# A change to a kernel

A Trainium2 kernel in Tile. Each change is traced through the code before it is run; then its result is given, and at the end why.

## The inputs

From the reference program:

~~~python
D_MODEL = 1024
BATCH = 1
SEQ = 512
DEPTH = 2
N_MIXERS = 4
HEAD_DIM = 64
N_HEADS_GROUP = D_MODEL // (N_MIXERS * HEAD_DIM)
GROUP_WIDTH = N_HEADS_GROUP * HEAD_DIM
MIX_WIDTH = N_MIXERS * GROUP_WIDTH
Q_BLK = 128
GRID_W = 64
NA_ROWS = 8
NA_COLS = 16
DIFF_QK_DIM = HEAD_DIM // 2
DIL_PATTERNS = ((128, 1), (512, 4), (2048, 16))
MLA_Q_RANK = D_MODEL // 4
MLA_KV_RANK = D_MODEL // 8
MLA_NOPE = HEAD_DIM
MLA_ROPE = HEAD_DIM // 2
MLA_V = HEAD_DIM
ROPE_THETA = 10000.0
T5_BUCKETS = 32
T5_MAX_DIST = 1024
T5_HEADS = 2 * N_HEADS_GROUP
D_FF = ((8 * D_MODEL + 3 * 256 - 1) // (3 * 256)) * 256
IN_WIDTH = 9 * GROUP_WIDTH + MLA_Q_RANK + MLA_KV_RANK + MLA_ROPE
EPS = 1e-6
kernel_name = 'hybrid_parallel_heads_encoder'
_drawn_inputs = setup_inputs
def setup_inputs(seed: int = 0) -> dict:
    key = jax.random.key(seed)
    ks = jax.random.split(key, 17)
    H = N_HEADS_GROUP
    def nrm(k, shape, scale):
        return jax.random.normal(k, shape, jnp.float32) * scale
    return {
        'x': nrm(ks[0], (BATCH, SEQ, D_MODEL), 1.0),
        'attn_norm': 1.0 + nrm(ks[1], (DEPTH, D_MODEL), 0.05),
        'w_in': nrm(ks[2], (DEPTH, D_MODEL, IN_WIDTH), D_MODEL ** -0.5),
        'na_rpb': nrm(ks[3], (DEPTH, H, 2 * NA_ROWS - 1, 2 * NA_COLS - 1), 0.1),
        'diff_lambda': nrm(ks[4], (DEPTH, 4, DIFF_QK_DIM), 0.1),
        'diff_subln': 1.0 + nrm(ks[5], (DEPTH, HEAD_DIM), 0.05),
        'mla_q_norm': 1.0 + nrm(ks[6], (DEPTH, MLA_Q_RANK), 0.05),
        'w_uq': nrm(ks[7], (DEPTH, MLA_Q_RANK, H * (MLA_NOPE + MLA_ROPE)), MLA_Q_RANK ** -0.5),
        'mla_kv_norm': 1.0 + nrm(ks[8], (DEPTH, MLA_KV_RANK), 0.05),
        'w_ukv': nrm(ks[9], (DEPTH, MLA_KV_RANK, H * (MLA_NOPE + MLA_V)), MLA_KV_RANK ** -0.5),
        't5_table': nrm(ks[10], (T5_BUCKETS, T5_HEADS), 0.1),
        'w_o': nrm(ks[11], (DEPTH, MIX_WIDTH, D_MODEL), MIX_WIDTH ** -0.5),
        'ffn_norm': 1.0 + nrm(ks[12], (DEPTH, D_MODEL), 0.05),
        'w_gate': nrm(ks[13], (DEPTH, D_MODEL, D_FF), D_MODEL ** -0.5),
        'w_up': nrm(ks[14], (DEPTH, D_MODEL, D_FF), D_MODEL ** -0.5),
        'w_down': nrm(ks[15], (DEPTH, D_FF, D_MODEL), D_FF ** -0.5),
        'final_norm': 1.0 + nrm(ks[16], (D_MODEL,), 0.05),
    }
def setup_inputs(seed=0):
    import zlib
    import numpy as np
    out = dict(_drawn_inputs(seed))
    spreads = {}
    factors = {'na_rpb': 5.962, 'mla_q_norm': 8.0, 'mla_kv_norm': 8.0}
    for name, (base, spread) in spreads.items():
        noise = np.random.default_rng([zlib.crc32(name.encode()), seed]).standard_normal(out[name].shape)
        drawn = base * np.exp(spread * noise) if base else spread * noise
        out[name] = __import__('jax').numpy.asarray(drawn.astype(out[name].dtype))
    for name, factor in factors.items():
        out[name] = (out[name] * factor).astype(out[name].dtype)
    return out
~~~

## The kernel

This version passes the check below. Parts that the changes do not touch are left out, as marked.

~~~python
import math
from contextlib import ExitStack
import numpy as np
import concourse.bass as bass
import concourse.tile as tile
from concourse import mybir
from concourse.masks import make_identity
from concourse._compat import with_exitstack
F32 = mybir.dt.float32
F32R = mybir.dt.float32r
AF = mybir.ActivationFunctionType
ALU = mybir.AluOpType
AX = mybir.AxisListType
PSUM = bass.MemoryType.PSUM
P = 128
D = 1024
S = 512
NL = 2
KD = D // P
DFF = 2816
KF = DFF // P
EPS = 1e-6
# ... lines 23 to 36 stand in the diff
    cst = pool("cst")
    wts = pool("wts")
# ... lines 39 to 47 stand in the diff
        made = {}
        def at(k):
            if k // 2 not in made:
                made[k // 2] = wide(f"x{nm}{k // 2}")
            return made[k // 2][:, k % 2, :]
        return at
    x = res_tiles("in")
    for k in range(KD):
        nc.sync.dma_start(x(k), xT[:, k, :])
    gn = cst.tile([P, G_N], F32, name="gn")
    nc.sync.dma_start(gn, gains)
    ident = cst.tile([P, P], F32, name="ident")
    make_identity(nc, ident)
    ones = cst.tile([P, P], F32, name="ones")
    nc.vector.memset(ones, 1.0)
    mhalf = cst.tile([P, 8], F32, name="mhalf")
    nc.vector.memset(mhalf, -0.5)
    hblk = cst.tile([P, 2], F32, name="hblk")
# ... lines 66 to 68 left out
    def slab(src, n, lo_eng, nm):
        raw = wts.tile([P, SLAB], F32, tag="raw", name=f"raw_{nm}", bufs=3)
        nc.sync.dma_start(raw[:, :n], src)
        hi = wts.tile([P, SLAB], F32R, tag="whi", name=f"whi_{nm}", bufs=2)
        lo = wts.tile([P, SLAB], F32R, tag="wlo", name=f"wlo_{nm}", bufs=2)
        nc.scalar.copy(hi[:, :n], raw[:, :n])
        step = 512 if lo_eng is nc.gpsimd else SLAB
        for c in range(0, n, step):
            c = slice(c, min(n, c + step))
            lo_eng.tensor_tensor(lo[:, c], raw[:, c], hi[:, c].bitcast(F32), op=ALU.subtract)
        return hi, lo
    def split(hi, lo, src, hi_eng=None):
        nc.scalar.copy(hi, src)
        nc.vector.tensor_tensor(lo, src, hi.bitcast(F32), op=ALU.subtract)
    def dense(pt, w, xs, wcol, first=True, last=True, n=None):
        whi, wlo = w
        nk = len(xs)
        for k in range(nk):
            nc.tensor.matmul(pt, whi[:, k, wcol], xs[k][:, 0, :], start=first and k == 0, stop=False)
            nc.tensor.matmul(pt, whi[:, k, wcol], xs[k][:, 1, :], start=False, stop=False)
        for k in range(nk):
            nc.tensor.matmul(pt, wlo[:, k, wcol], xs[k][:, 0, :], start=False, stop=last and k == nk - 1)
    def norm_inputs(x, gcol, nm):
        hs = []
        acc = cst.tile([P, S], F32, tag="ssq", name=f"ssq_{nm}", bufs=1)
# ... lines 94 to 100 left out
        for k in range(KD):
            if k == 0:
                nc.scalar.activation(acc, x(k), AF.Square)
            else:
                sq = cst.tile([P, S], F32, tag="sq", name=f"sq_{nm}{k}", bufs=2)
# ... lines 106 to 108 left out
    def inv_rms(sums, n, nm):
        pt = stat_bank(f"ms_{nm}")
        for c in range(4):
            for i, t in enumerate(sums):
                nc.tensor.matmul(pt[:, c : c + 1], t[:, c * P : (c + 1) * P], ones[:, :1],
                                 start=i == 0, stop=i == len(sums) - 1)
        col = cst.tile([P, 4], F32, tag="col", name=f"col_{nm}", bufs=4)
        nc.vector.tensor_scalar(col, pt[:, :4], 1.0 / n, EPS, op0=ALU.mult, op1=ALU.add)
        r = cst.tile([P, 4], F32, tag="rcol", name=f"rcol_{nm}", bufs=4)
        nc.gpsimd.tensor_tensor(r, col, mhalf[:, :4], op=ALU.pow)
        dg = cst.tile([P, 4, P], F32, tag="sq", name=f"dg_{nm}", bufs=2)
        nc.vector.tensor_tensor(dg, ident.unsqueeze(1).to_broadcast([P, 4, P]),
                                r.unsqueeze(2).to_broadcast([P, 4, P]), op=ALU.mult)
        pb = stat_bank(f"bc_{nm}")
        nc.tensor.matmul(pb, ones, dg.rearrange("p a b -> p (a b)"), start=True, stop=True)
        bc = cst.tile([P, S], F32, tag="bc", name=f"bc_{nm}", bufs=3)
        nc.scalar.copy(bc, pb)
        return r, bc
# ... lines 127 to 129 left out
        t = wts.tile([P, SLAB], F32, tag="raw", name=f"raw_sel{i}", bufs=3)
# ... lines 131 to 134 left out
    def spread(pt, s, order, src):
        step, off = ((128, 64), (160, 32))[order]
        w = selr[order]
        nc.tensor.matmul(pt, w[:, step * s + off : step * s + off + P], src[:, 0, :], start=True, stop=False)
        nc.tensor.matmul(pt, w[:, step * s : step * s + P], src[:, 1, :], start=False, stop=True)
# ... lines 140 to 145 left out
    oh = wts.tile([32, SLAB], F32, tag="raw", name="oh", bufs=3)
    nc.sync.dma_start(oh, onehot)
    cr = wts.tile([8, SLAB], F32, tag="raw", name="cr", bufs=3)
# ... lines 149 to 152 left out
        pt = acc_bank(f"t5_{i}")
        c = slice(i * 512, (i + 1) * 512)
        nc.tensor.matmul(pt[:8], tab, oh[:, c], start=True, stop=True)
        tbs = cst.tile([8, 512], F32, tag="sq", name=f"tbs{i}", bufs=2)
# ... lines 157 to 161 left out
    for l in range(NL):
        init = 0.8 - 0.6 * math.exp(-0.3 * l)
        sm = cst.tile([P, 2], F32, name=f"lsum{l}")
# ... lines 165 to 174 left out
    def attention(l, xsrc, x, hs, ssq, pl):
        r_col, r_bc = inv_rms([ssq], D, f"at{l}")
        wi = lambda i: w_in[l, i]
        k8 = lambda w, c: tuple(t.rearrange("p (k c) -> p k c", c=c) for t in w)
        ALL = slice(0, P)
        def st_tile(nm):
            return pl.tile([P, 2, S], F32R, tag="st", name=f"{nm}_{l}", bufs=NST)
        def in_tile(i, nm):
            w = k8(slab(wi(i), SLAB, nc.gpsimd, f"{nm}{l}"), P)
            pt = acc_bank(f"ip_{nm}{l}")
            dense(pt, w, hs, ALL)
            return pt
        def tmp(nm):
            return pl.tile([P, S], F32, tag="qf", name=f"{nm}_{l}", bufs=4)
        def pair_q(qf, nm):
            q = st_tile(f"qs_{nm}")
            nc.scalar.copy(q[0:64, 0, :], qf[0:64])
            nc.scalar.copy(q[64:128, 1, :], qf[64:128])
            nc.vector.tensor_tensor(q[64:128, 0, :], qf[0:64], q[0:64, 0, :].bitcast(F32), op=ALU.subtract)
            nc.vector.tensor_tensor(q[0:64, 1, :], qf[64:128], q[64:128, 1, :].bitcast(F32), op=ALU.subtract)
            return q
        def pair_k(kf, nm):
            ks = []
            for h in range(2):
                k = st_tile(f"ks_{nm}{h}")
                a, b = slice(64 * h, 64 * h + 64), slice(64 - 64 * h, 128 - 64 * h)
                nc.scalar.copy(k[a, 0, :], kf[a])
                nc.scalar.copy(k[b, 0, :], kf[a])
                nc.vector.tensor_tensor(k[a, 1, :], kf[a], k[a, 0, :].bitcast(F32), op=ALU.subtract)
                nc.gpsimd.tensor_tensor(k[b, 1, :], kf[a], k[a, 0, :].bitcast(F32), op=ALU.subtract)
                ks.append(k)
            return ks
        def scaled(pt, sc, bc, nm):
            t = tmp(nm)
            nc.vector.scalar_tensor_tensor(t, pt, sc, bc, op0=ALU.mult, op1=ALU.mult)
            return t
        def v_tokens(lhs, rhs, nk, col, nm):
            vh = pl.tile([P, 4, 256], F32R, tag="v", name=f"vh_{nm}{l}", bufs=4)
            vl = pl.tile([P, 4, 256], F32R, tag="v", name=f"vl_{nm}{l}", bufs=4)
# ... lines 214 to 228 left out
        def in_values(i, nm):
            wa = k8(slab(wi(i), SLAB, nc.gpsimd, f"v{nm}a{l}"), 256)
            wb = k8(slab(wi(i + 1), SLAB, nc.gpsimd, f"v{nm}b{l}"), 256)
            rhs = lambda k: tuple(t[:, k % 4, :] for t in (wa if k < 4 else wb))
            return v_tokens(hs, rhs, KD, r_col, nm)
        mix = {}
        def mix_tile(m, p):
            mix[m, p] = pl.tile([P, 2, S], F32R, tag="mix", name=f"mix{m}{p}_{l}", bufs=4)
            return mix[m, p]
        def soft(sc, bias, n, nm):
# ... lines 239 to 241 left out
            if bias is None:
                nc.vector.tensor_reduce(mx, sc, axis=AX.X, op=ALU.min)
                src = sc
            else:
                src = e[:, :n]
                nc.vector.tensor_tensor_reduce(out=src, in0=sc, in1=bias, scale=1.0, scalar=BIG,
                                               op0=ALU.add, op1=ALU.min, accum_out=mx)
            nc.scalar.activation(e[:, :n], src, AF.Exp, bias=mx, scale=-1.0, accum_out=den)
# ... lines 250 to 252 left out
        def score_bank(nm):
            return ps.tile([P, 512], F32, tag="sc", name=f"sc_{nm}", bufs=2)
        def transposed(e, dst, lo, pos):
            tp = ps.tile([P, 512], F32, tag="tp", name="tp", bufs=2)
            for j in range(4):
                nc.tensor.transpose(tp[:, j * P : (j + 1) * P], e[:, j * P : (j + 1) * P], ident)
            tv = tp.rearrange("p (j q) -> p j q", j=4)
            nc.scalar.copy(dst[:, :, pos], tv)
            nc.vector.tensor_tensor(lo[:, :, pos], tv, dst[:, :, pos].bitcast(F32), op=ALU.subtract)
        def attend(unit, v, m, p, fin):
            vh, vl = v
            for hh in range(2):
                nm = f"{m}{p}{hh}{l}"
                pv = ps.tile([P, 512], F32, tag="pv", name=f"pv_{nm}", bufs=1)
                for qp in range(2):
                    th = pl.tile([P, 4, 256], F32R, tag="PT", name=f"th_{nm}{qp}", bufs=4)
                    tl = pl.tile([P, 4, 256], F32R, tag="PT", name=f"tl_{nm}{qp}", bufs=4)
                    for qq in range(2):
                        e = unit(hh, 2 * qp + qq, f"{nm}{qp}{qq}")
                        transposed(e, th, tl, slice(qq * P, (qq + 1) * P))
                    o = pv[:, qp * 256 : (qp + 1) * 256]
                    vs = slice(p * P, (p + 1) * P)
                    for j in range(4):
# ... lines 276 to 282 stand in the diff
                r = slice(64 * hh, 64 * hh + 64)
                split(mt[r, 0, :], mt[r, 1, :], pv[r])
            return fin
        def rope_tile(nm):
# ... lines 287 to 314 stand in the diff
            nc.vector.tensor_tensor(ka[:32], ka[:32], r_bc[:32], op=ALU.mult)
            kr = pl.tile([P, S], F32R, tag="kr", name=f"krs_{l}", bufs=1)
            nc.scalar.copy(kr[0:32], ka[0:32])
# ... lines 318 to 394 stand in the diff
            def unit(hh, qb, nm):
                if hh not in tt:
                    tt[hh] = t5_tile(4 + 2 * p + hh)
                sc = score_bank(nm)
                t = slice(qb * P, (qb + 1) * P)
                nc.tensor.matmul(sc, q[:, hh, t], k[hh][:, 0, :], start=True, stop=False)
                nc.tensor.matmul(sc, q[:, hh, t], k[hh][:, 1, :], start=False, stop=True)
# ... lines 402 to 430 stand in the diff
                    tt[hh] = t5_tile(2 * p + hh)
                t = slice(qb * P, (qb + 1) * P)
# ... lines 433 to 439 stand in the diff
                nc.vector.tensor_scalar(e1, e1, r1, nlam[l], op0=ALU.mult, op1=ALU.mult)
                nc.vector.scalar_tensor_tensor(e0, e0, r0, e1, op0=ALU.mult, op1=ALU.add)
                return e0
# ... lines 443 to 449 stand in the diff
            for c in range(4):
                nc.tensor.matmul(pt[:, 2 * c : 2 * c + 2], sq[:, c * P : (c + 1) * P], hblk, start=True, stop=True)
            col = pl.tile([P, 8], F32, tag="bcol", name=f"obc{p}_{l}", bufs=2)
            nc.vector.tensor_scalar(col, pt[:, :8], 1.0 / 64, EPS, op0=ALU.mult, op1=ALU.add)
            rc = pl.tile([P, 8], F32, tag="bcol", name=f"obr{p}_{l}", bufs=2)
            nc.gpsimd.tensor_tensor(rc, col, mhalf, op=ALU.pow)
            rs = cst.tile([P, 8, 64], F32, tag="sq", name=f"obw{p}_{l}", bufs=2)
            nc.vector.tensor_copy(rs, rc.unsqueeze(2).to_broadcast([P, 8, 64]))
            pb = stat_bank(f"obb{p}{l}")
# ... lines 459 to 462 left out
            nc.vector.scalar_tensor_tensor(of, of, subg[:, l : l + 1], pb, op0=ALU.mult, op1=ALU.mult)
            mt = mix_tile(1, p)
            split(mt[:, 0, :], mt[:, 1, :], of)
# ... lines 466 to 473 left out
        def a_bias():
            raw = wts.tile([P, 4, 144], F32, tag="raw", name=f"nar_{l}", bufs=3)
            a = na_in[l]
            for h in range(4):
                nc.sync.dma_start(raw[:, h, :], bass.AP(tensor=a.tensor, offset=a.offset + 272 * h,
                                                        ap=[[1, P], [1, 144]]))
            bi = pl.tile([P, 4, 2, P], F32, tag="st", name=f"nabi_{l}", bufs=NST)
            for s in range(2):
                nc.vector.tensor_tensor(bi[:, :, s, :], nmask[:, s, :].unsqueeze(1).to_broadcast([P, 4, P]),
                                        raw[:, :, 143 - 16 * s : 15 - 16 * s if s == 0 else None : -1], op=ALU.subtract)
            rw = wts.tile([P, 4, 8, 24], F32, tag="raw", name=f"naw_{l}", bufs=3)
            a = na_ed[l]
            for r in range(8):
                nc.sync.dma_start(
                    rw[16 * r : 16 * r + 16].rearrange("p h a b -> p h (a b)"),
                    bass.AP(tensor=a.tensor, offset=a.offset + 24 * (7 - r), ap=[[4 * 368, 16], [368, 4], [1, 192]]))
            be = pl.tile([P, 4, 2, P], F32, tag="st", name=f"nabe_{l}", bufs=NST)
            for s in range(2):
# ... lines 492 to 521 stand in the diff
            bi, be = bias
            mt = mix_tile(0, p)
            place = [(0, 0), (3, 0), (0, 1), (1, 0), (1, 1), (2, 0), (2, 1), (3, 1)]
            for hh in range(2):
                nm = f"0{p}{hh}{l}"
                kk = k[hh].rearrange("p t (r j i) -> p t j r i", r=8, j=4)
                ee = []
                for b2 in range(2):
                    sc = score_bank(f"{nm}{b2}")
                    e2 = pl.tile([P, S], F32, tag="E", name=f"e_{nm}{b2}", bufs=4)
                    for bb in range(2):
                        b = 2 * b2 + bb
                        c = slice(bb * 256, (bb + 1) * 256)
                        jj = slice(b, b + 2) if b < 3 else slice(0, 4, 3)
                        lhs = q[:, hh, b * P : (b + 1) * P]
                        nc.tensor.matmul(sc[:, c], lhs, kk[:, 0, jj], start=True, stop=False)
                        nc.tensor.matmul(sc[:, c], lhs, kk[:, 1, jj], start=False, stop=True)
# ... lines 539 to 541 left out
                        bt = (bi if b < 3 else be)[:, 2 * p + hh].rearrange("p s k -> p (s k)")
                        nc.vector.tensor_tensor_reduce(out=e2[:, c], in0=sc[:, c], in1=bt, scale=1.0, scalar=BIG,
                                                       op0=ALU.add, op1=ALU.min, accum_out=mx)
                        nc.scalar.activation(e2[:, c], e2[:, c], AF.Exp, bias=mx, scale=-1.0, accum_out=den)
                        nc.vector.reciprocal(rd, den)
                        nc.vector.tensor_scalar(e2[:, c], e2[:, c], rd, None, op0=ALU.mult)
                    ee.append(e2)
                th = pl.tile([P, 8, P], F32R, tag="PT", name=f"th_{nm}", bufs=4)
                tl = pl.tile([P, 8, P], F32R, tag="PT", name=f"tl_{nm}", bufs=4)
                for g in range(2):
                    tp = ps.tile([P, 512], F32, tag="tp", name=f"tp_{nm}{g}", bufs=2)
                    for u in range(4):
                        b, s = place[4 * g + u]
                        c0 = (b % 2) * 256 + s * P
                        nc.tensor.transpose(tp[:, u * P : (u + 1) * P], ee[b // 2][:, c0 : c0 + P], ident)
                    split(th[:, 4 * g : 4 * g + 4, :].rearrange("p a b -> p (a b)"),
                          tl[:, 4 * g : 4 * g + 4, :].rearrange("p a b -> p (a b)"), tp)
                pv = ps.tile([P, 512], F32, tag="pv", name=f"pv_{nm}", bufs=1)
                pvb = pv.rearrange("p (b q) -> p b q", b=4)
                vs = slice(p * P, (p + 1) * P)
                outs = {0: slice(0, 4, 3), 1: slice(0, 2), 2: slice(1, 3), 3: slice(2, 4)}
                for n, j in enumerate((0, 2, 1, 3)):
                    o = pvb[:, outs[j], :]
                    ms = ((vh, th), (vh, tl), (vl, th))
                    for i, (vv, pp) in enumerate(ms):
                        nc.tensor.matmul(o, vv[:, j, vs], pp[:, 2 * j : 2 * j + 2, :],
                                         start=n == 0 and i == 0, stop=n == 3 and i == 2,
                                         skip_group_check=True)
# ... lines 570 to 611 stand in the diff
        for m in range(KF):
            pts = []
            for j in range(2):
                w = slab(w_gu[l, m, j], SLAB, nc.vector, f"gu{m}{j}{l}")
                w = tuple(t.rearrange("p (k c) -> p k c", c=P) for t in w)
                pt = acc_bank(f"gu{m}{j}{l}")
                dense(pt, w, hs, slice(0, P))
                pts.append(pt)
            t = lambda n: pl.tile([P, S], F32, tag=n, name=f"{n}{m}_{l}", bufs=2)
            g, u, th = t("g"), t("u"), t("th")
            nc.vector.tensor_tensor(g, pts[0], r_bc, op=ALU.mult)
            nc.scalar.activation(th, g, AF.Tanh, scale=0.5)
            nc.vector.scalar_tensor_tensor(u, pts[1], 0.5, r_bc, op0=ALU.mult, op1=ALU.mult)
            nc.vector.scalar_tensor_tensor(th, th, 1.0, g, op0=ALU.add, op1=ALU.mult)
            nc.gpsimd.tensor_tensor(u, u, th, op=ALU.mult)
            a = pl.tile([P, 2, S], F32R, tag="act", name=f"act{m}_{l}", bufs=KF)
            split(a[:, 0, :], a[:, 1, :], u)
            act.append(a)
        for m in range(KD):
            pt = acc_bank(f"dn{m}{l}")
            for i, k0 in enumerate(range(0, KF, 8)):
                n = min(8, KF - k0)
                w = slab(w_dn[l, m][:, k0 * P : (k0 + n) * P], n * P, nc.vector, f"dn{m}{i}{l}")
                w = tuple(t.rearrange("p (k c) -> p k c", c=P) for t in w)
                dense(pt, w, act[k0 : k0 + n], slice(0, P), first=k0 == 0, last=k0 + n == KF)
            nc.vector.tensor_tensor(x(m), x(m), pt, op=ALU.add)
            if l + 1 < NL:
                nc.sync.dma_start(xd[:, m, :], x(m))
    subg = cst.tile([P, NL], F32, name="subg")
    for l in range(NL):
        nc.vector.tensor_scalar(subg[:, l : l + 1], gn[:, G_SUB + l : G_SUB + l + 1],
                                1.0 - (0.8 - 0.6 * math.exp(-0.3 * l)), None, op0=ALU.mult)
    for l in range(NL):
# ... lines 645 to 647 left out
        with tc.tile_pool(name=f"att{l}", bufs=1) as pl:
            attention(l, xd if l else xT, x, hs, ssq, pl)
        hs, ssq = norm_inputs(x, G_FFN + KD * l, f"f{l}")
        with tc.tile_pool(name=f"ffn{l}", bufs=1) as pl:
            ffn(l, x, hs, ssq, pl)
    acc = cst.tile([P, S], F32, tag="ssq", name="ssq_fin", bufs=1)
    for k in range(KD):
        if k == 0:
            nc.scalar.activation(acc, x(k), AF.Square)
        else:
            sq = cst.tile([P, S], F32, tag="sq", name=f"sq_fin{k}", bufs=2)
            nc.scalar.activation(sq, x(k), AF.Square)
            nc.vector.tensor_tensor(acc, acc, sq, op=ALU.add)
    _, bc = inv_rms([acc], D, "fin")
# ... lines 662 to 671 left out
def _layout(i):
# ... lines 673 to 675 left out
    o["xT"] = a["x"][0].T.reshape(KD, P, S).transpose(1, 0, 2)
    cols = lambda v: v.reshape(-1, P).T
    o["gains"] = np.concatenate(
        [cols(a["attn_norm"]), cols(a["ffn_norm"]), cols(a["final_norm"]), cols(a["mla_q_norm"]),
         cols(a["mla_kv_norm"]), np.concatenate([a["diff_subln"].T] * 2, 0)], 1)
    o["lamv"] = a["diff_lambda"].reshape(NL, 4, 32)
    wi, kr = [], []
    half = np.concatenate([np.arange(16, 32), np.arange(16)])
    for l in range(NL):
        w = a["w_in"][l]
        g = lambda j, n=256: w[:, 256 * j : 256 * j + n]
        sl = [_tiles(g(9), P), _tiles(w[:, 2560:2688], P)]
        for q, k, v in ((6, 7, 8), (3, 4, 5)):
            vv = g(v)
            sl.append(np.stack([_tiles(vv[s : s + 512], 256)[0] for s in (0, 512)]))
            tq, tk = _tiles(g(q), P), _tiles(g(k), P)
            sl.append(np.stack([tq[0], tk[0], tq[1], tk[1]]))
        sl.append(_tiles(g(2), P))
        tq, tk = _tiles(g(0), P), _tiles(g(1), P)
        sl.append(np.stack([tq[0], tk[0], tq[1], tk[1]]))
        wi.append(np.concatenate(sl, 0))
        r = w[:, 2688:2720]
        kr.append(_tiles(np.concatenate([r, r[:, half]], 1), 64)[0])
    o["w_in"] = np.stack(wi)
    o["w_kr"] = np.stack(kr)
    uq, ukv, wo, gu, dn = [], [], [], [], []
    for l in range(NL):
        w = a["w_uq"][l].reshape(256, 4, 96)
        w = np.concatenate([w[:, :, :64].reshape(256, 256), w[:, :, 64:].reshape(256, 128),
                            w[:, :, 64:][:, :, half].reshape(256, 128)], 1)
# ... lines 706 to 716 stand in the diff
    o["na_in"] = np.concatenate([np.zeros((NL, 4, 16), f), rp[..., 7:23].reshape(NL, 4, 240),
                                 np.zeros((NL, 4, 16), f)], 2)[..., ::-1]
    z = np.zeros((NL, 4, 15, 1), f)
    sides = [np.concatenate([rp[..., 8:31], z], 3).reshape(NL, 4, 360),
             np.concatenate([rp[..., 0:23], z], 3).reshape(NL, 4, 360)]
    ed = []
    for t in sides:
        for c in range(8):
            n = 7 - c
            ed.append(np.concatenate([t[..., n:], np.zeros((NL, 4, n + 8), f)], 2))
    o["na_ed"] = np.stack(ed, 1)
    d = 511 - np.arange(SLAB)
    oh = np.zeros((32, SLAB), f)
    oh[_bucket(d), np.arange(SLAB)] = 1.0
# ... lines 731 to 734 left out
    o["crow"] = np.concatenate([np.zeros((4, SLAB), f), np.tile(row, (4, 1))], 0)
    inv = np.power(f(10000.0), -np.arange(16, dtype=f) / f(16))
    ang = np.arange(S, dtype=f)[:, None] * inv[None, :]
    cos, sin = np.cos(ang).T.astype(f), np.sin(ang).T.astype(f)
    o["rope"] = np.stack([np.tile(np.concatenate([cos, cos], 0), (4, 1)),
# ... lines 740 to 744 left out
            s[32 * q + m, c + m] = 1.0
    o["sel"] = s
    i1 = np.arange(P) % 16
    mk = np.zeros((P, 2, P), f)
    mk[:, 0] = np.where(i1[None, :] >= i1[:, None], 0, BIG)
    mk[:, 1] = np.where(i1[None, :] < i1[:, None], 0, BIG)
    o["na_mask"] = mk
# ... lines 752 to 758 stand in the diff
    from concourse.bass_utils import run_bass_kernel_spmd as _run
    nc = _bacc.Bacc("TRN2", target_bir_lowering=False, num_devices=1)
    data = _layout(inputs)
    arrays, args = {}, []
    for name in _INS:
        a = data[name]
# ... lines 765 to 771 stand in the diff
    return np.ascontiguousarray(got.transpose(1, 0, 2).reshape(D, S).T)[None]
~~~

## The check

Each version is built for the chip and then run in the instruction-level simulator with its race detector on. The run must end, and the outputs must be finite and agree with the reference within bounds. A version can fail by a data race, a semaphore race, a deadlock, NaN or inf, wrong values, a read of memory that it has not written, or a refusal by the build. The simulator fills memory that was never written with NaN and refuses most reads of bytes that still belong to an earlier tile. Tile gives a tile its slot at its first write; tiles of one tag take their slots in the order in which the code first writes them, while other ready work may be reordered; a deadlock over slots is found when the kernel is built.

## Change 1, to the kernel above

~~~diff
--- before.py
+++ after.py
@@ -23,14 +23,14 @@
 BIG = 3.0e38
 SLAB = 1024
 SEL0, SEL1 = 576, 640
+TCKW = dict(schedule_with_timeline_sim=True)
 NST = 9
-TCKW = dict(schedule_with_timeline_sim=True)
 G_ATT, G_FFN, G_FIN, G_MQ, G_MKV, G_SUB = 0, 16, 32, 40, 44, 46
 G_N = 48
 IN_D, IN_C, IN_B, IN_A = 0, 3, 9, 15
 N_IN = 21
 @with_exitstack
-def tile_encoder(ctx, tc, xT, gains, lamv, w_in, w_kr, w_uq, w_ukv, w_o, w_gu, w_dn,
+def tile_encoder(ctx, tc, xT, gains, lamv, w_in, w_kr, w_uq, w_ukv, w_o0, w_o1, w_o2, w_gu, w_dn,
                  t5, na_in, na_ed, onehot, crow, rope, sel, na_mask, na_emask, out):
     nc = tc.nc
     pool = lambda name, **k: ctx.enter_context(tc.tile_pool(name=name, bufs=1, **k))
@@ -39,9 +39,9 @@
     ps = pool("ps", space=PSUM)
     drm = pool("drm", space=bass.MemoryType.DRAM)
     def acc_bank(nm):
-        return ps.tile([P, 512], F32, tag="acc", name=nm, bufs=3)
+        return ps.tile([P, 512], F32, tag="acc", name=nm, bufs=2)
     def stat_bank(nm):
-        return ps.tile([P, 512], F32, tag="tp", name=nm, bufs=2)
+        return ps.tile([P, 512], F32, tag="sm", name=nm, bufs=1)
     def wide(nm, dt=F32):
         return cst.tile([P, 2, S], dt, tag="h", name=nm, bufs=12)
     def res_tiles(nm):
@@ -276,7 +276,9 @@
                         nc.tensor.matmul(o, vh[:, j, vs], th[:, j, :], start=j == 0, stop=False)
                         nc.tensor.matmul(o, vh[:, j, vs], tl[:, j, :], start=False, stop=False)
                         nc.tensor.matmul(o, vl[:, j, vs], th[:, j, :], start=False, stop=j == 3)
-                fin(hh, pv)
+                    if qp == 1:
+                        fin(hh, pv)
+                    yield
         def plain_fin(m, p):
             mt = mix_tile(m, p)
             def fin(hh, pv):
@@ -287,28 +289,28 @@
             t = wts.tile([P, 2, S], F32, tag="raw", name=f"rope{nm}_{l}", bufs=3)
             nc.sync.dma_start(t, rope)
             return t
-        def d_inputs():
-            sums, cqs = [], []
-            for i in range(2):
-                pt = in_tile(IN_D + i, f"cq{i}")
-                cqf = pl.tile([P, S], F32, tag="qf", name=f"cq{i}_{l}", bufs=4)
-                nc.vector.tensor_tensor(cqf, pt, r_bc, op=ALU.mult)
-                sq = cst.tile([P, S], F32, tag="sq", name=f"cqs{i}_{l}", bufs=2)
-                nc.scalar.activation(sq, cqf, AF.Square)
-                sums.append(sq)
-                cqs.append(cqf)
-            pt = in_tile(IN_D + 2, "ckv")
-            ckf = pl.tile([P, S], F32, tag="qf", name=f"ckv_{l}", bufs=4)
-            nc.vector.tensor_tensor(ckf, pt, r_bc, op=ALU.mult)
-            sq = cst.tile([P, S], F32, tag="sq", name=f"cks_{l}", bufs=2)
-            nc.scalar.activation(sq, ckf, AF.Square)
-            _, fq = inv_rms(sums, 256, f"q{l}")
+        def d_latent(i, nm):
+            pt = in_tile(IN_D + i, nm)
+            f = tmp(nm)
+            nc.vector.tensor_tensor(f, pt, r_bc, op=ALU.mult)
+            return f
+        def d_square(f, nm):
+            sq = cst.tile([P, S], F32, tag="sq", name=f"{nm}_{l}", bufs=2)
+            nc.scalar.activation(sq, f, AF.Square)
+            return sq
+        def d_normed(s, g0, nm):
+            t = wide(f"cn_{nm}_{l}", F32R)
+            g = gn[:, g0 : g0 + 1]
+            nc.scalar.activation(t[:, 0, :], s, AF.Copy, scale=g)
+            nc.vector.scalar_tensor_tensor(t[:, 1, :], s, g, t[:, 0, :].bitcast(F32),
+                                           op0=ALU.mult, op1=ALU.subtract)
+            return t
+        def d_rope_key():
             ropeT = rope_tile("k")
             w = k8(slab(w_kr[l], 512, nc.gpsimd, f"kr{l}"), 64)
             pt = acc_bank(f"kr{l}")
             dense(pt[:64], w, hs, slice(0, 64))
-            ka = tmp("kra")
-            kb = tmp("krb")
+            ka, kb = tmp("kra"), tmp("krb")
             nc.vector.tensor_tensor(ka[:32], pt[0:32], ropeT[0:32, 0, :], op=ALU.mult)
             nc.vector.tensor_tensor(kb[:32], pt[32:64], ropeT[32:64, 1, :], op=ALU.mult)
             nc.vector.tensor_tensor(ka[:32], ka[:32], kb[:32], op=ALU.add)
@@ -318,77 +320,64 @@
             nc.scalar.copy(kr[64:96], ka[0:32])
             nc.vector.tensor_tensor(kr[32:64], ka[0:32], kr[0:32].bitcast(F32), op=ALU.subtract)
             nc.vector.tensor_tensor(kr[96:128], ka[0:32], kr[0:32].bitcast(F32), op=ALU.subtract)
-            fkc, fk = inv_rms([sq], 128, f"kv{l}")
-            def normed(srcs, g0, nm):
-                o = []
-                for i, s in enumerate(srcs):
-                    t = wide(f"cn_{nm}{i}_{l}", F32R)
-                    g = gn[:, g0 + i : g0 + i + 1]
-                    nc.scalar.activation(t[:, 0, :], s, AF.Copy, scale=g)
-                    nc.vector.scalar_tensor_tensor(t[:, 1, :], s, g, t[:, 0, :].bitcast(F32),
-                                                   op0=ALU.mult, op1=ALU.subtract)
-                    o.append(t)
-                return o
-            cn = normed(cqs, G_MQ + 2 * l, "q")
-            kn = normed([ckf], G_MKV + l, "k")
-            return cn, kn, fq, fk, fkc, kr
-        def d_project(dn):
+            return kr
+        def d_weights():
+            wq = k8(slab(w_uq[l], SLAB, nc.gpsimd, f"uq{l}"), 512)
+            wk = k8(slab(w_ukv[l], 512, nc.gpsimd, f"ukv{l}"), 512)
+            return wq, wk
+        def d_pair(p, dn, ws):
             cn, kn, fq, fk, fkc, kr = dn
-            sc = -(96.0 ** -0.5)
-            wq = k8(slab(w_uq[l], SLAB, nc.gpsimd, f"uq{l}"), 512)
-            qs, kss = [], []
-            wk = k8(slab(w_ukv[l], 512, nc.gpsimd, f"ukv{l}"), 512)
-            for p in range(2):
-                pt = acc_bank(f"uq{p}{l}")
-                dense(pt, wq, cn, slice(p * P, (p + 1) * P))
-                qs.append(pair_q(scaled(pt, sc, fq, f"qn{p}"), f"d{p}"))
-                pt = acc_bank(f"uk{p}{l}")
-                dense(pt, wk, kn, slice(p * P, (p + 1) * P))
-                kss.append(pair_k(scaled(pt, 1.0, fk, f"kn{p}"), f"d{p}"))
+            wq, wk = ws
+            pt = acc_bank(f"uq{p}{l}")
+            dense(pt, wq, cn, slice(p * P, (p + 1) * P))
+            q = pair_q(scaled(pt, -(96.0 ** -0.5), fq, f"qn{p}"), f"d{p}")
+            pt = acc_bank(f"uk{p}{l}")
+            dense(pt, wk, kn, slice(p * P, (p + 1) * P))
+            return q, pair_k(scaled(pt, 1.0, fk, f"kn{p}"), f"d{p}")
+        def d_rest(dn, ws):
+            cn, kn, fq, fk, fkc, kr = dn
+            wq, wk = ws
             v = v_tokens(kn, lambda k: tuple(t[:, 0, 256:512] for t in wk), 1, fkc, "d")
             ropeT = rope_tile("q")
-            ra = pl.tile([P, S], F32, tag="qf", name=f"ra_{l}", bufs=4)
-            rb = pl.tile([P, S], F32, tag="qf", name=f"rb_{l}", bufs=4)
+            ra, rb = tmp("ra"), tmp("rb")
             for i, t in enumerate((ra, rb)):
                 pt = acc_bank(f"ur{i}{l}")
                 dense(pt, wq, cn, slice((2 + i) * P, (3 + i) * P))
-                nc.vector.scalar_tensor_tensor(t, pt, sc, ropeT[:, i, :], op0=ALU.mult, op1=ALU.mult)
+                nc.vector.scalar_tensor_tensor(t, pt, -(96.0 ** -0.5), ropeT[:, i, :], op0=ALU.mult, op1=ALU.mult)
             nc.vector.tensor_tensor(ra, ra, rb, op=ALU.add)
             nc.vector.tensor_tensor(ra, ra, fq, op=ALU.mult)
-            rn = pl.tile([P, 2, S], F32R, tag="st", name=f"rn_{l}", bufs=NST)
+            rn = st_tile("rn")
             split(rn[:, 0, :], rn[:, 1, :], ra)
             qr = []
             for hp in range(2):
-                t = pl.tile([P, 2, S], F32R, tag="st", name=f"qr{hp}_{l}", bufs=NST)
+                t = st_tile(f"qr{hp}")
                 for hh in range(2):
-                    h = 2 * hp + hh
-                    pt = acc_bank(f"qr{h}{l}")
-                    spread(pt, h, 0, rn)
+                    pt = stat_bank(f"qr{hp}{hh}{l}")
+                    spread(pt, 2 * hp + hh, 0, rn)
                     nc.scalar.copy(t[:, hh, :], pt)
                 qr.append(t)
-            return qs, kss, qr, kr, v
-        def d_attend(p, prj):
-            qs, kss, qr, kr, v = prj
+            return qr, v
+        def d_attend(p, qk, rest, kr):
+            (q, ks), (qr, v) = qk, rest
             def unit(hh, qb, nm):
                 sc = score_bank(nm)
                 t = slice(qb * P, (qb + 1) * P)
-                nc.tensor.matmul(sc, qs[p][:, hh, t], kss[p][hh][:, 0, :], start=True, stop=False)
-                nc.tensor.matmul(sc, qs[p][:, hh, t], kss[p][hh][:, 1, :], start=False, stop=False)
+                nc.tensor.matmul(sc, q[:, hh, t], ks[hh][:, 0, :], start=True, stop=False)
+                nc.tensor.matmul(sc, q[:, hh, t], ks[hh][:, 1, :], start=False, stop=False)
                 nc.tensor.matmul(sc, qr[p][:, hh, t], kr, start=False, stop=True)
                 e, rd = soft(sc, None, S, nm)
                 nc.vector.tensor_scalar(e, e, rd, None, op0=ALU.mult)
                 return e
-            attend(unit, v, 3, p, plain_fin(3, p))
+            yield from attend(unit, v, 3, p, plain_fin(3, p))
         def t5_tile(h):
             t = pl.tile([P, 896], F32, tag="aux", name=f"t5_{h}_{l}", bufs=2)
             a = tb[h : h + 1, :]
             nc.sync.dma_start(t, bass.AP(tensor=a.tensor, offset=a.offset, ap=[[1, P], [1, 896]]))
             return t
-        def c_project(p):
-            i = IN_C + 2 + 2 * p
-            q = pair_q(scaled(in_tile(i, f"qc{p}"), -0.125, r_bc, f"qc{p}"), f"c{p}")
-            k = pair_k(scaled(in_tile(i + 1, f"kc{p}"), 1.0, r_bc, f"kc{p}"), f"c{p}")
-            return q, k
+        def c_query(p):
+            return pair_q(scaled(in_tile(IN_C + 2 + 2 * p, f"qc{p}"), -0.125, r_bc, f"qc{p}"), f"c{p}")
+        def c_key(p):
+            return pair_k(scaled(in_tile(IN_C + 3 + 2 * p, f"kc{p}"), 1.0, r_bc, f"kc{p}"), f"c{p}")
         def c_attend(p, prj, v):
             q, k = prj
             tt = {}
@@ -402,29 +391,28 @@
                 e, rd = soft(sc, tt[hh][:, 511 + P * qb : P * qb - 1 if qb else None : -1], S, nm)
                 nc.vector.tensor_scalar(e, e, rd, None, op0=ALU.mult)
                 return e
-            attend(unit, v, 2, p, plain_fin(2, p))
-        def b_project(p):
-            i = IN_B + 2 + 2 * p
-            nat = []
-            for j, (sc, nm) in enumerate(((-(32.0 ** -0.5), "qb"), (1.0, "kb"))):
-                f = scaled(in_tile(i + j, f"{nm}{p}"), sc, r_bc, f"{nm}{p}")
-                t = pl.tile([P, 2, S], F32R, tag="st", name=f"{nm}n{p}_{l}", bufs=NST)
-                split(t[:, 0, :], t[:, 1, :], f)
-                nat.append(t)
-            st = []
-            for s in range(4):
-                t = st_tile(f"sb{p}{s}")
-                for j in range(2):
-                    pt = acc_bank(f"sb{p}{s}{j}{l}")
-                    spread(pt, s, j, nat[j])
-                    if j == 0:
-                        nc.scalar.copy(t[:, j, :], pt)
-                    else:
-                        nc.vector.tensor_copy(t[:, j, :], pt)
-                st.append(t)
-            return st
-        def b_attend(p, st, v):
-            tt = {}
+            yield from attend(unit, v, 2, p, plain_fin(2, p))
+        def b_natural(p, j):
+            sc, nm = ((-(32.0 ** -0.5), "qb"), (1.0, "kb"))[j]
+            f = scaled(in_tile(IN_B + 2 + 2 * p + j, f"{nm}{p}"), sc, r_bc, f"{nm}{p}")
+            t = pl.tile([P, 2, S], F32R, tag="st", name=f"{nm}n{p}_{l}", bufs=NST)
+            split(t[:, 0, :], t[:, 1, :], f)
+            return t
+        def b_attend(p, nat, v):
+            tt, st = {}, {}
+            def stacks(hh):
+                st[hh] = []
+                for c in range(2):
+                    t = st_tile(f"sb{p}{hh}{c}")
+                    for j in range(2):
+                        pt = stat_bank(f"sb{p}{hh}{c}{j}{l}")
+                        spread(pt, 2 * hh + c, j, nat[j])
+                        if j == 0:
+                            nc.scalar.copy(t[:, j, :], pt)
+                        else:
+                            nc.vector.tensor_copy(t[:, j, :], pt)
+                    st[hh].append(t)
+            stacks(0)
             of = pl.tile([P, S], F32, tag="qf", name=f"ob{p}_{l}", bufs=4)
             def unit(hh, qb, nm):
                 if hh not in tt:
@@ -433,7 +421,7 @@
                 es = []
                 for c in range(2):
                     sc = score_bank(f"{nm}{c}")
-                    s = st[2 * hh + c]
+                    s = st[hh][c]
                     nc.tensor.matmul(sc, s[:, 0, t], s[:, 1, :], start=True, stop=True)
                     es.append(soft(sc, tt[hh][:, 511 + P * qb : P * qb - 1 if qb else None : -1], S, f"{nm}{c}"))
                 (e0, r0), (e1, r1) = es
@@ -443,7 +431,10 @@
             def fin(hh, pv):
                 r = slice(64 * hh, 64 * hh + 64)
                 nc.scalar.copy(of[r], pv[r])
-            attend(unit, v, 1, p, fin)
+            for g in attend(unit, v, 1, p, fin):
+                if 1 not in st:
+                    stacks(1)
+                yield
             sq = cst.tile([P, S], F32, tag="sq", name=f"obs{p}_{l}", bufs=2)
             nc.scalar.activation(sq, of, AF.Square)
             pt = stat_bank(f"obm{p}{l}")
@@ -492,30 +483,31 @@
                 nc.gpsimd.tensor_scalar(be[:, :, s, :].rearrange("p h (a b) -> p h a b", a=8), rw[:, :, :, 0:16],
                                         -1.0, emask[:, s : s + 1], op0=ALU.mult, op1=ALU.add)
             return bi, be
-        def a_project(p):
-            i = IN_A + 2 + 2 * p
-            pt = in_tile(i, f"qa{p}")
+        def a_query(p):
+            pt = in_tile(IN_A + 2 + 2 * p, f"qa{p}")
             f = tmp(f"qa{p}")
             nc.vector.tensor_tensor(q3(f), blk3(pt), blk3(r_bc), op=ALU.mult)
             nc.vector.tensor_tensor(qe(f), edge(pt), edge(r_bc), op=ALU.mult)
-            q = pair_q(f, f"a{p}")
-            k = pair_k(scaled(in_tile(i + 1, f"ka{p}"), -0.125, r_bc, f"ka{p}"), f"a{p}")
-            return q, k
-        def a_values():
-            vh = pl.tile([P, 4, 256], F32R, tag="v", name=f"vh_a{l}", bufs=4)
-            vl = pl.tile([P, 4, 256], F32R, tag="v", name=f"vl_a{l}", bufs=4)
-            for p in range(2):
+            return pair_q(f, f"a{p}")
+        def a_key(p):
+            return pair_k(scaled(in_tile(IN_A + 3 + 2 * p, f"ka{p}"), -0.125, r_bc, f"ka{p}"), f"a{p}")
+        va = []
+        def a_values(p):
+            if not va:
+                va.append(pl.tile([P, 4, 256], F32R, tag="v", name=f"vh_a{l}", bufs=4))
+                va.append(pl.tile([P, 4, 256], F32R, tag="v", name=f"vl_a{l}", bufs=4))
+            vh, vl = va
+            if True:
                 pt = in_tile(IN_A + p, f"va{p}")
                 f = tmp(f"va{p}")
                 cols = lambda t: t.rearrange("p (r j i) -> p j r i", r=8, j=4)
                 nc.vector.tensor_tensor(f.rearrange("p (j r i) -> p j r i", j=4, r=8), cols(pt), cols(r_bc),
                                         op=ALU.mult)
-                tp = acc_bank(f"vat{p}{l}")
+                tp = stat_bank(f"vat{p}{l}")
                 for j in range(4):
                     nc.tensor.transpose(tp[:, j * P : (j + 1) * P], f[:, j * P : (j + 1) * P], ident)
                 c = slice(p * P, (p + 1) * P)
                 split(vh[:, :, c], vl[:, :, c], tp.rearrange("p (j d) -> p j d", j=4))
-            return vh, vl
         def a_attend(p, prj, v, bias):
             q, k = prj
             vh, vl = v
@@ -570,42 +562,75 @@
                 r = slice(64 * hh, 64 * hh + 64)
                 for f, g in ((blk3, q3), (edge, qe)):
                     split(f(mt[r, 0, :]), f(mt[r, 1, :]), g(pv[r]))
-        def out_part(part, kts, last):
-            for mp in range(4):
-                w = slab(w_o[l, part, mp], SLAB, nc.gpsimd, f"wo{part}{mp}{l}")
-                w = tuple(t.rearrange("p (m k c) -> p m k c", m=2, k=4) for t in w)
-                for mm in range(2):
-                    m = 2 * mp + mm
-                    pt = acc_bank(f"wo{part}{m}{l}")
-                    dense(pt, (w[0][:, mm], w[1][:, mm]), kts, ALL)
-                    if part == 0:
-                        xi = cst.tile([P, S], F32, tag="sq", name=f"xi{m}_{l}", bufs=2)
-                        nc.sync.dma_start(xi, xsrc[:, m, :])
-                        nc.vector.tensor_tensor(x(m), xi, pt, op=ALU.add)
-                    else:
-                        nc.vector.tensor_tensor(x(m), x(m), pt, op=ALU.add)
-        vb = in_values(IN_B, "b")
-        pb0 = b_project(0)
-        b_attend(0, pb0, vb)
-        pb1 = b_project(1)
-        dn = d_inputs()
-        b_attend(1, pb1, vb)
-        pd = d_project(dn)
-        vc = in_values(IN_C, "c")
-        pc0 = c_project(0)
-        d_attend(0, pd)
-        pc1 = c_project(1)
-        d_attend(1, pd)
-        va = a_values()
-        pa0 = a_project(0)
-        c_attend(0, pc0, vc)
-        ab = a_bias()
-        pa1 = a_project(1)
-        c_attend(1, pc1, vc)
-        out_part(0, [mix[1, 0], mix[1, 1], mix[3, 0], mix[3, 1]], False)
-        a_attend(0, pa0, va, ab)
-        a_attend(1, pa1, va, ab)
-        out_part(1, [mix[2, 0], mix[2, 1], mix[0, 0], mix[0, 1]], True)
+                yield
+        def out_tiles(part, ms, kts, first):
+            nk = len(kts)
+            w = slab((w_o0, w_o1, w_o2)[part][l][:, ms[0] * nk * P : (ms[-1] + 1) * nk * P], SLAB, nc.gpsimd, f"wo{part}{ms[0]}{l}")
+            w = tuple(t.rearrange("p (m k c) -> p m k c", m=len(ms), k=nk) for t in w)
+            for i, m in enumerate(ms):
+                pt = acc_bank(f"wo{part}{m}{l}")
+                dense(pt, (w[0][:, i], w[1][:, i]), kts, ALL)
+                if first:
+                    xi = cst.tile([P, S], F32, tag="sq", name=f"xi{m}_{l}", bufs=2)
+                    nc.sync.dma_start(xi, xsrc[:, m, :])
+                    nc.vector.tensor_tensor(x(m), xi, pt, op=ALU.add)
+                else:
+                    nc.vector.tensor_tensor(x(m), x(m), pt, op=ALU.add)
+        g = {}
+        def put(name, fn):
+            def piece():
+                g[name] = fn()
+            return piece
+        def run(steps, pieces):
+            pieces = list(pieces)
+            for i, _ in enumerate(steps):
+                if i < len(pieces):
+                    for f in pieces[i]:
+                        f()
+        mixes = lambda m: [mix[m, 0], mix[m, 1]]
+        out4 = lambda part, m0, ms, first: (lambda: out_tiles(part, list(range(m0, m0 + 4)), mixes(ms), first))
+        g["vb"] = in_values(IN_B, "b")
+        nb = [[b_natural(0, 0), b_natural(0, 1)], []]
+        run(b_attend(0, nb[0], g["vb"]), [
+            [lambda: nb[1].append(b_natural(1, 0))],
+            [lambda: nb[1].append(b_natural(1, 1))],
+            [put("cq0", lambda: d_latent(0, "cq0")), put("sq0", lambda: d_square(g["cq0"], "sq0"))],
+            [put("cq1", lambda: d_latent(1, "cq1")), put("sq1", lambda: d_square(g["cq1"], "sq1"))],
+        ])
+        def q_stats():
+            g["fq"] = inv_rms([g["sq0"], g["sq1"]], 256, f"q{l}")[1]
+            g["cn"] = [d_normed(g[f"cq{i}"], G_MQ + 2 * l + i, f"q{i}") for i in range(2)]
+        def kv_stats():
+            g["fkc"], g["fk"] = inv_rms([g["sqk"]], 128, f"kv{l}")
+            g["kn"] = [d_normed(g["ckv"], G_MKV + l, "k")]
+        def dn():
+            return g["cn"], g["kn"], g["fq"], g["fk"], g["fkc"], g["kr"]
+        run(b_attend(1, nb[1], g["vb"]), [
+            [q_stats, put("ckv", lambda: d_latent(2, "ckv")), put("sqk", lambda: d_square(g["ckv"], "sqk"))],
+            [kv_stats, put("kr", d_rope_key)],
+            [put("wd", d_weights), put("d0", lambda: d_pair(0, dn(), g["wd"]))],
+            [put("d1", lambda: d_pair(1, dn(), g["wd"])), put("dr", lambda: d_rest(dn(), g["wd"]))],
+        ])
+        run(d_attend(0, g["d0"], g["dr"], g["kr"]), [
+            [], [put("vc", lambda: in_values(IN_C, "c"))], [put("cq", lambda: c_query(0))], [put("ck", lambda: c_key(0))],
+        ])
+        run(d_attend(1, g["d1"], g["dr"], g["kr"]), [
+            [out4(0, 0, 1, True)], [out4(0, 4, 1, True)], [], [],
+        ])
+        run(c_attend(0, (g["cq"], g["ck"]), g["vc"]), [
+            [put("cq", lambda: c_query(1))], [put("ck", lambda: c_key(1))], [lambda: a_values(0)], [lambda: a_values(1)],
+        ])
+        run(c_attend(1, (g["cq"], g["ck"]), g["vc"]), [
+            [put("aq", lambda: a_query(0))], [put("ak", lambda: a_key(0))], [put("ab", a_bias)], [],
+        ])
+        run(a_attend(0, (g["aq"], g["ak"]), va, g["ab"]), [
+            [put("aq", lambda: a_query(1)), put("ak", lambda: a_key(1))], [out4(1, 0, 3, False)],
+        ])
+        run(a_attend(1, (g["aq"], g["ak"]), va, g["ab"]), [
+            [out4(1, 4, 3, False)], [],
+        ])
+        for m in range(0, 8, 2):
+            out_tiles(2, [m, m + 1], mixes(2) + mixes(0), False)
     def ffn(l, x, hs, ssq, pl):
         _, r_bc = inv_rms([ssq], D, f"ff{l}")
         act = []
@@ -706,11 +731,13 @@
         uq.append(_tiles(w, 512)[0])
         w = a["w_ukv"][l].reshape(128, 4, 128)
         ukv.append(np.concatenate([w[:, :, :64].reshape(128, 256), w[:, :, 64:].reshape(128, 256)], 1))
-        w = a["w_o"][l].reshape(8, P, 4, 2, P)
-        wo.append(np.stack([w[[2, 3, 6, 7]], w[[4, 5, 0, 1]]]).transpose(0, 3, 2, 4, 1, 5).reshape(2, 4, P, SLAB))
+        w = a["w_o"][l].reshape(8, P, 8, P)
+        wo.append([w[k].transpose(1, 2, 0, 3).reshape(P, -1) for k in ([2, 3], [6, 7], [4, 5, 0, 1])])
         gu.append(np.stack([_tiles(a["w_gate"][l], P), _tiles(a["w_up"][l], P)], 1))
         dn.append(_tiles(a["w_down"][l], P))
-    o["w_uq"], o["w_ukv"], o["w_o"] = np.stack(uq), np.stack(ukv), np.stack(wo)
+    o["w_uq"], o["w_ukv"] = np.stack(uq), np.stack(ukv)
+    for j in range(3):
+        o[f"w_o{j}"] = np.stack([w[j] for w in wo])
     o["w_gu"], o["w_dn"] = np.stack(gu), np.stack(dn)
     o["t5"] = a["t5_table"]
     rp = a["na_rpb"]
@@ -752,7 +779,7 @@
     side = (np.arange(P) // 8) % 2
     o["na_emask"] = np.stack([np.where(side == 0, 0, BIG), np.where(side == 1, 0, BIG)], 1).astype(f)
     return {n: np.ascontiguousarray(v) for n, v in o.items()}
-_INS = ["xT", "gains", "lamv", "w_in", "w_kr", "w_uq", "w_ukv", "w_o", "w_gu", "w_dn", "t5", "na_in", "na_ed",
+_INS = ["xT", "gains", "lamv", "w_in", "w_kr", "w_uq", "w_ukv", "w_o0", "w_o1", "w_o2", "w_gu", "w_dn", "t5", "na_in", "na_ed",
         "onehot", "crow", "rope", "sel", "na_mask", "na_emask"]
 def kernel(**inputs):
     import concourse.bacc as _bacc
@@ -765,7 +792,7 @@
         arrays[f"in_{name}_dram"] = a
         args.append(nc.dram_tensor(f"in_{name}_dram", a.shape, mybir.dt.from_np(a.dtype), kind="ExternalInput").ap())
     args.append(nc.dram_tensor("out_0_dram", (P, KD, S), F32, kind="ExternalOutput").ap())
-    with tile.TileContext(nc) as tc:
+    with tile.TileContext(nc, **TCKW) as tc:
         tile_encoder(tc, *args)
     r = _run(nc, [arrays], core_ids=[0])
     got = r.results[0]["out_0_dram"]
~~~

### Trace

**Step 1, the hunks in order.**
- `TCKW` moves, and `w_o` becomes `w_o0, w_o1, w_o2` in the signature.
- `acc_bank` goes from 3 slots to 2. `stat_bank` leaves tag `tp` for a new tag `sm` with `bufs=1`.
- `attend` becomes a generator with one `yield` per (hh, qp), and `fin` is called at qp == 1.
- D's input and projection code is cut into `d_latent`, `d_square`, `d_normed`, `d_rope_key`, `d_weights`, `d_pair`, `d_rest` (among their tags are `qf`, `sq`, `h`, `kr`, `st`, `v`, `raw`).
- C's projections are split. B's stacks are built per head through `stat_bank`.
- `b_attend` wraps `attend` and keeps its tail after the loop.
- A's projections are split, `a_values` takes p, and `a_attend` yields per hh.
- `out_part` becomes `out_tiles` with three weight arrays.
- The schedule is now `run(steps, pieces)`.
- The layout and `_INS` gain `w_o0..2`, and `TileContext` receives `TCKW`.

**Step 2, PSUM total.** The tags are acc 2, sm 1, sc 2, tp 2 and pv 1, which makes 8 banks of 2 KiB. The skill page on PSUM gives 8 banks per partition. The sum fits exactly.

**Step 3, output weights.** Does each slab slice hold 1024 columns? In part 0, nk = 2 and `ms` has 4 entries, so 4*2*128 = 1024. The last such slice runs from 4*256 = 1024 to 2048. Part 2 has nk = 4 and pairs of m, so 2*4*128 = 1024, and the last is 3072 to 4096. `w[k].transpose(1, 2, 0, 3)` has the order (partition, m, k, c), matching `"p (m k c)"`. The argument order in `_INS` equals the signature. Closed.

**Step 4, generator order.** `attend` yields 2*2 = 4 times. `run` executes `pieces[i]` after yield i, then resumes. After `pieces[3]` the generator resumes and runs the tail of `b_attend`. So the tail's code comes after piece 3. The arguments of the generators are evaluated at the call, so rebinding `g["cq"]` later does not alter the q that c_attend(0) holds. `nb[1]` has both entries before `b_attend(1, ...)` starts.

**Step 5, tag `st`, 9 slots.** In b_attend(0) there are 2 natural tiles, 4 stacks and 2 natural tiles of pair 1, 8 in all. In b_attend(1) the last piece asks for d1 (3), rn and qr0, qr1 on top of d0 (3), which is 9 once the stacks are released. All stack readers stand before the fourth yield. `ck` for pair 0 comes after the last d_attend(0) unit, when d0 can be released: 3 + 2 + 1 + 2 = 8. The A phase holds 3 + 2 + 3 = 8. No cycle here.

**Step 6, tag `v`, 4 slots.** The order is vb, vd, vc, va, two each. vc is first written in d_attend(0) piece 1, after all readers of vb. va comes after all readers of vd. Closed.

**Step 7, tag `mix`, 4 slots.** The order is 10, 11, 30, 31, 20, 21, 00, 01. Tiles 20 and 21 reuse 10 and 11, whose readers `out4(0, ...)` stand in d_attend(1). Tile 00 needs 30 or 31 back, and their last reader `out4(1, 4, 3, False)` stands later, in a_attend(1). Is that a cycle? Those matmuls use acc, raw, whi and wlo, whose earlier tiles in order are aq1, ak1 and the weights; none reads mix 00. Other ready work may be reordered, so no cycle is shown, though the placement is fragile.

**Step 8, tag `qf`, 4 slots.** Late in b_attend(0), of_0, cq0 and cq1 are live, plus a passing kb1. of_0 is released only by the tail's multiply and `split`, so the tail must be able to run.

**Step 9, tag `sq`, 2 slots, across the tail of b_attend(0).** Who holds the slots when the tail wants one? Piece 2 runs `put("sq0", lambda: d_square(g["cq0"], "sq0"))` and piece 3 the same for sq1. `d_square` writes `cst.tile([P, S], F32, tag="sq", ..., bufs=2)`. The only reader of either is
`g["fq"] = inv_rms([g["sq0"], g["sq1"]], 256, ...)`
in `q_stats`, which stands in piece 0 of b_attend(1). So sq0 and sq1 occupy both slots from pieces 2 and 3 until those reads.

The tail comes next in the code: `sq = cst.tile([P, S], F32, tag="sq", name=f"obs{p}_{l}", bufs=2)` and `nc.scalar.activation(sq, of, AF.Square)`. That is the third new tile after sq0 and sq1, and it must wait until one is released.

**Step 10, can `q_stats` be moved ahead to release them?** Its matmuls depend only on the squares and `ones`, so by data they are ready. They write `pt = stat_bank(f"ms_{nm}")`, tag `sm`, one slot. The tiles of `sm` in code order here are:
1. stack banks of b_attend(0);
2. `obm00` from the tail, `pt = stat_bank(f"obm{p}{l}")`;
3. `obb00`;
4. four banks of `stacks(0)` of b_attend(1);
5. `ms_q0`.

First writes of one tag keep this order, so `ms_q0` cannot be written before `obm00`. The first write of `obm00` is `nc.tensor.matmul(pt[:, 2 * c : 2 * c + 2], sq[:, c * P : (c + 1) * P], hblk, ...)`, which reads obs0.

The chain is: obs0 needs the slot of sq0 or sq1; these need the `ms_q0` matmuls; `ms_q0` needs `obm00` written and released; `obm00` needs obs0. It closes on itself, with no path out by reordering. Swapping obs0 before sq1 is also excluded, since tag `sq` keeps its order. The removed code had `d_inputs()` take its squares and read them in one call, with no B tail between.

**Step 11, the rest of that tag.** `obw0`, also `sq`, would meet the same full tag. In b_attend(1), `sqk` is one tile, read by `kv_stats` in the next piece, before the tail. That place is sound.

**Step 12, tag `h`, 12 slots.** hs holds 8; cn and kn hold 3 and are last read in `d_rest`. The 4 new x tiles are first written after that, 8 + 4 = 12. The lines where x is rebound are left out; by the printed lines nothing contradicts it.

**Step 13, weighing.** The `mix` order of step 7 is only fragile. The circle of steps 9 and 10 exists on every schedule, in layer 0, and is met while slots are assigned, before anything is simulated. No earlier refusal was found in operands or space. The forecast is a deadlock over the slots of `sq` and `sm`, found at the build.

Verdict before the run: it deadlocks (chance of passing: 3 in 100).

### Result

The version deadlocked.

~~~text
DeadlockException: Deadlock detected!
Tile t5_4_0_2235 (needed by I-2236, InstDMACopy from kernel.py::375) is waiting for a slot of tag 'aux' of pool 'att0' (bufs=2); all of that tag's slots are held by t5_2_0_918, t5_3_0_1199.
Tile obs0_0_874 (needed by I-875, InstActivation from kernel.py::439) is waiting for a slot of tag 'sq' of pool 'cst' (bufs=2); all of that tag's slots are held by sq0_0_767, sq1_0_872.
Tile uk00_1294 (needed by I-1295, InstMatmult from kernel.py::87) is waiting for a slot of tag 'acc' of pool 'ps' (bufs=2); all of that tag's slots are held by kr0_1160, uq00_1280.
Tile raw_vcb0_1613 (needed by I-1614, InstDMACopy from kernel.py::71) is waiting for a slot of tag 'raw' of pool 'wts' (bufs=3); all of that tag's slots are held by raw_vca0_1606, ropek_0_1152, ropeq_0_1433.
Tile whi_vca0_1608 (needed by I-1610, InstTensorCopy from kernel.py::74) is waiting for a slot of tag 'whi' of pool 'wts' (bufs=2); all of that tag's slots are held by whi_ukv0_1276, whi_uq0_1269.
If the tiles on a line above must be live at the same time, raise bufs= for their tag or give some of them another tag.
  line 795, in kernel: with tile.TileContext(nc, **TCKW) as tc:
~~~

## Trying a fix

Steps 9 and 10 found it: the message's obs0_0_874 waits on tag 'sq', held by sq0_0_767 and sq1_0_872. The squares must be taken beside their reader, in q_stats, after the B tail. The mix placement of step 7 has a related hold across its successor, so its readers move before mix 00 too.

~~~diff
--- before.py
+++ after.py
@@ -595,9 +595,9 @@
             [lambda: nb[1].append(b_natural(1, 0))],
             [lambda: nb[1].append(b_natural(1, 1))],
-            [put("cq0", lambda: d_latent(0, "cq0")), put("sq0", lambda: d_square(g["cq0"], "sq0"))],
-            [put("cq1", lambda: d_latent(1, "cq1")), put("sq1", lambda: d_square(g["cq1"], "sq1"))],
+            [put("cq0", lambda: d_latent(0, "cq0"))],
+            [put("cq1", lambda: d_latent(1, "cq1"))],
         ])
         def q_stats():
-            g["fq"] = inv_rms([g["sq0"], g["sq1"]], 256, f"q{l}")[1]
+            g["fq"] = inv_rms([d_square(g[f"cq{i}"], f"sq{i}") for i in range(2)], 256, f"q{l}")[1]
             g["cn"] = [d_normed(g[f"cq{i}"], G_MQ + 2 * l + i, f"q{i}") for i in range(2)]
         def kv_stats():
@@ -622,11 +622,12 @@
         ])
         run(c_attend(1, (g["cq"], g["ck"]), g["vc"]), [
-            [put("aq", lambda: a_query(0))], [put("ak", lambda: a_key(0))], [put("ab", a_bias)], [],
+            [put("aq", lambda: a_query(0))], [put("ak", lambda: a_key(0))], [put("ab", a_bias)],
+            [out4(1, 0, 3, False), out4(1, 4, 3, False)],
         ])
         run(a_attend(0, (g["aq"], g["ak"]), va, g["ab"]), [
-            [put("aq", lambda: a_query(1)), put("ak", lambda: a_key(1))], [out4(1, 0, 3, False)],
+            [put("aq", lambda: a_query(1)), put("ak", lambda: a_key(1))], [],
         ])
         run(a_attend(1, (g["aq"], g["ak"]), va, g["ab"]), [
-            [out4(1, 4, 3, False)], [],
+            [], [],
         ])
         for m in range(0, 8, 2):
~~~

Tag sq now runs obs0, obw0, sq0, sq1, then the diagonal of q, each waiting only on readers earlier in the code. cq0 and cq1 keep two of four qf slots across the tail, as before, beside ob0. Mix 30 and 31 are read before mix 00 is written. No tile or space is added. The other waits listed look downstream. Left-out v_tokens lines, with two acc banks, and values never yet simulated remain the risk. Chance of passing: 81 in 100.

The patched version passed the check.

The run confirms that the circle over `sq` and `sm` is gone; the patched version was not run on a chip. The patch cures the fault. It gives up taking the q squares among pair 0's B units and the part 1 output tiles as filler in A. The "related hold" on `mix` was never shown to be a fault, and no run tested those hunks alone. By the code, a third `sq` slot, space allowing, would also break this circle; it was not tried. The forecast guessed at left-out `v_tokens` lines.

## Why change 1 failed

The deciding rule is that tiles of one tag are first written in code order, so when all of a tag's slots are held and their last readers can run only after the tile that waits for one of them, none is released. A reader that merely stands later in the code may be moved ahead. Ready data does not help a reader whose own bank stands behind a bank that depends on the waiter in a one-slot tag. Before the change, `d_inputs()` took its squares and read them in one call, and statistics banks had two slots of `tp`. Its third square, `cks`, was also asked for before the readers of the first two, but those readers depended on nothing behind `cks` and could go first.

On a chip. The build stops while the instructions are being ordered, so no program exists and nothing reaches a chip.

The trace in hindsight. Steps 9 and 10 decided it, including the `sm` link that the message does not print. One step is false in a detail. Step 10's list of `sm` leaves out the four banks of `stacks(1)` of `b_attend(1)`: the loop `for g in attend(unit, v, 1, p, fin):` calls `stacks(1)` before its first `yield`, so before piece 0 and `ms_q0`. Eight stack banks, not four, stand between `obb00` and `ms_q0`; `obm00` still stands ahead of them all, so the circle is unchanged. The recounts hold: 8 banks; 1024 columns per output slab; `st` at 8, 9, 8 and 8 tiles; four `sm` banks in `stacks(0)`; 8 + 4 = 12 in tag `h`. Step 7 left the `mix` order as "fragile". The patched version moves those readers ahead of mix 00, so its run does not settle whether the first order would build. Step 11's view that `sqk` is read before the second tail agrees with the code, and the patched version keeps that placement and builds. Step 12 rested partly on left-out lines about `x`; the patched version keeps those allocations.

To carry over. When a producer and its reader are moved to different sides of other code, such as a generator's tail, list the tiles of each small tag in the new code order, and check that no tile asked for in between needs a slot whose release depends on that tile, through its data or through the order of a second tag, such as a one-slot PSUM tag.
